# A change to a kernel

A Trainium2 kernel in Tile. Each change is traced through the code before it is run; then its result is given, and at the end why.

## The inputs

From the reference program:

~~~python
D_MODEL = 1024
BATCH = 1
SEQ = 512
DEPTH = 1
CTX_LEN = 256
GRID_W = 64
MIX_W = 2 * D_MODEL
SSD_HEADDIM = 64
SSD_W = 3 * MIX_W // 4
SSD_HEADS = SSD_W // SSD_HEADDIM
SSD_GROUPS = 4
SSD_HPG = SSD_HEADS // SSD_GROUPS
SSD_STATE = 128
SSD_CONV = 5
SSD_CHUNK = 128
CONV_CH = SSD_W + 2 * SSD_GROUPS * SSD_STATE
XBCDT_COLS = CONV_CH + 2 * SSD_HEADS
POOL_W = MIX_W - SSD_W
POOL_WINDOWS = (2, 4, 8, 16)
POOL_GROUPS = len(POOL_WINDOWS)
POOL_GW = POOL_W // POOL_GROUPS
IN_COLS = XBCDT_COLS + SSD_W + POOL_W
N_EXPERTS = 32
TOP_K = 4
D_FF = D_MODEL
SWIGLU_ALPHA = 1.702
SWIGLU_LIMIT = 7.0
MOE_BLOCK = 128
RMS_EPS = 1e-6
kernel_name = "hybrid_ssd_pool_moe_prefix_dit"
_drawn_inputs = setup_inputs
def setup_inputs(seed: int = 0) -> dict:
    key = jax.random.key(seed)
    ks = jax.random.split(key, 25)
    f32 = jnp.float32
    def nrm(k, shape, s):
        return jax.random.normal(k, shape, f32) * s
    dt0 = jnp.exp(jax.random.uniform(ks[10], (DEPTH, 2, SSD_HEADS), f32,
                                     math.log(1e-3), math.log(1e-1)))
    return {
        "x": nrm(ks[0], (BATCH, SEQ, D_MODEL), 1.0),
        "c": nrm(ks[1], (BATCH, D_MODEL), 1.0),
        "ctx": nrm(ks[2], (BATCH, CTX_LEN, D_MODEL), 1.0),
        "c_ctx": nrm(ks[3], (D_MODEL,), 1.0),
        "w_mod": nrm(ks[4], (DEPTH, D_MODEL, 6 * D_MODEL), 0.5 * D_MODEL ** -0.5),
        "b_mod": nrm(ks[5], (DEPTH, 6 * D_MODEL), 0.01),
        "norm1_w": 1.0 + nrm(ks[6], (DEPTH, D_MODEL), 0.02),
        "norm2_w": 1.0 + nrm(ks[7], (DEPTH, D_MODEL), 0.02),
        "w_in": nrm(ks[8], (DEPTH, D_MODEL, IN_COLS), D_MODEL ** -0.5),
        "conv_w": nrm(ks[9], (DEPTH, SSD_CONV, CONV_CH), SSD_CONV ** -0.5),
        "conv_b": nrm(ks[11], (DEPTH, CONV_CH), 0.01),
        "dt_bias": dt0 + jnp.log(-jnp.expm1(-dt0)),
        "a_log": jnp.log(jax.random.uniform(ks[12], (DEPTH, 2, SSD_HEADS), f32, 1.0, 16.0)),
        "d_skip": 1.0 + nrm(ks[13], (DEPTH, SSD_HEADS), 0.1),
        "ssd_norm_w": 1.0 + nrm(ks[14], (DEPTH, SSD_W), 0.02),
        "pool_w": nrm(ks[15], (DEPTH, POOL_GROUPS, POOL_GW, POOL_GW), POOL_GW ** -0.5),
        "pool_scale": 1.0 + nrm(ks[16], (DEPTH, POOL_W), 0.1),
        "w_out": nrm(ks[17], (DEPTH, MIX_W, D_MODEL), MIX_W ** -0.5),
        "router_w": nrm(ks[18], (DEPTH, D_MODEL, N_EXPERTS), D_MODEL ** -0.5),
        "router_b": nrm(ks[19], (DEPTH, N_EXPERTS), 0.01),
        "w1": nrm(ks[20], (DEPTH, N_EXPERTS, D_MODEL, 2 * D_FF), D_MODEL ** -0.5),
        "b1": nrm(ks[21], (DEPTH, N_EXPERTS, 2 * D_FF), 0.01),
        "w2": nrm(ks[22], (DEPTH, N_EXPERTS, D_FF, D_MODEL), D_FF ** -0.5),
        "b2": nrm(ks[23], (DEPTH, N_EXPERTS, D_MODEL), 0.01),
        "final_norm_w": 1.0 + nrm(ks[24], (D_MODEL,), 0.02),
    }
def setup_inputs(seed=0):
    import zlib
    import numpy as np
    out = dict(_drawn_inputs(seed))
    spreads = {}
    factors = {'ctx': 5.267,
     'c_ctx': 4.696,
     'b_mod': 2.959,
     'norm1_w': 4.801,
     'norm2_w': 10.602,
     'conv_b': 22.606,
     'd_skip': 200.0,
     'ssd_norm_w': 17.826,
     'pool_scale': 3.118,
     'router_b': 22.143,
     'b1': 25.575,
     'b2': 64.0,
     'final_norm_w': 22.306}
    for name, (base, spread) in spreads.items():
        noise = np.random.default_rng([zlib.crc32(name.encode()), seed]).standard_normal(out[name].shape)
        drawn = base * np.exp(spread * noise) if base else spread * noise
        out[name] = jnp.asarray(drawn.astype(out[name].dtype))
    for name, factor in factors.items():
        out[name] = (out[name] * factor).astype(out[name].dtype)
    return out
~~~

## The kernel

This version passes the check below. Parts that the changes do not touch are left out, as marked.

~~~python
import numpy as np
import concourse.bass as bass
from concourse import mybir
F32 = mybir.dt.float32
F32R = mybir.dt.float32r
BF16 = mybir.dt.bfloat16
I32 = mybir.dt.int32
U32 = mybir.dt.uint32
AF = mybir.ActivationFunctionType
ALU = mybir.AluOpType
AX = mybir.AxisListType
PSUM = bass.MemoryType.PSUM
DRAM = bass.MemoryType.DRAM
P = 128
D = 1024
KT = D // P
T = 512
# ... lines 18 to 24 left out
GW = HPG * HD
SSD_W = H * HD
COL_B = SSD_W
COL_C = COL_B + G * P
COL_DT = COL_C + G * P
COL_Z = COL_DT + 2 * H
COL_U = COL_Z + SSD_W
E = 32
FF = 1024
EPS = 1e-6
# ... lines 35 to 44 stand in the diff
    parts = {
        "ident": k == l,
        "up": k <= l,
        "ones": np.ones((P, P)),
    }
    cols = np.zeros((P, 16), np.float32)
    cols[:, 0] = np.arange(P)
    cols[:, 1] = T + np.arange(P)
    cols[:, 2] = -(T + np.arange(P))
    cols[:, 3] = np.arange(P) % E
    cols[:, 4] = np.arange(P) + 1
    parts["cols"] = cols
    parts["eid"] = np.broadcast_to(np.arange(E)[None, :], (P, E))
# ... lines 58 to 67 left out
    parts["iota1"] = np.broadcast_to(np.arange(1, P + 1)[None, :], (P, P))
    parts["rankp"] = np.broadcast_to(np.array(RANK)[None, :], (P, E))
    rows = np.zeros((P, 2, P), np.float32)
    rows[:E, 0, :] = np.arange(E)[:, None]
    rows[:E, 1, :] = np.array([sum(c) for c in CAPS])[:, None]
    parts["erow"] = rows[:, 0]
    parts["crow"] = rows[:, 1]
    at = 0
    arrs = []
    CONST["cuts"] = ("lowr", "pool2", "iota1")
    for n, a in parts.items():
        a = np.asarray(a, np.float32)
        CONST[n] = (at, at + a.shape[1])
        at += a.shape[1]
        arrs.append(a)
    return np.ascontiguousarray(np.concatenate(arrs, axis=1))
def mixer_and_moe(tc, a):
    nc = tc.nc
    SC, VE, PO, PE, SP = nc.scalar, nc.vector, nc.gpsimd, nc.tensor, nc.sync
    def c_(name):
        lo, hi = CONST[name]
        i = sum(lo >= c for c in CUTS[1:])
        return cons[i][:, lo - CUTS[i]:hi - CUTS[i]]
    CUTS = [0] + [CONST[n][0] for n in CONST["cuts"]] + [a["consts"].shape[1]]
# ... lines 92 to 106 left out
    def raw_tile(shape):
        return strm.tile(shape, F32, name="raw", tag="raw", bufs=RAW)
    cs_scr = dram.tile([2, NT, 32, P], F32, name="cs_scr")
    mod_scr = dram.tile([4, D], F32, name="mod_scr")
    h2_scr = dram.tile([T, D], F32, name="h2_scr")
    acc_scr = dram.tile([T, D], F32, name="acc_scr")
# ... lines 113 to 116 left out
    def as_rows(src):
        return src.rearrange("o (r p) -> (o r) p", p=P) if len(src.shape) == 2 else \
            src.rearrange("(r p) -> r p", p=P)
    ident = c_("ident")
    SP.dma_start(rows0[0:8, :], as_rows(a["c"]))
    SC.dma_start(ident, a["consts"][:, 0:P])
# ... lines 123 to 127 left out
    at = 0
    for src, n in ((a["norm1_w"], 8), (a["b_mod"][:, 0:2 * D], 16), (a["conv_b"], 20),
                   (a["ssd_norm_w"], 12), (a["pool_scale"], 4)):
        small.append((rows1[at:at + n, :], as_rows(src)))
# ... lines 132 to 138 left out
    TAGS = (("y", 2), ("y", 2), ("act", 1), ("ah", 1), ("xh", 1), ("al", 1), ("xl", 1), ("g2", 1))
    phx = tc.alloc_tile_pool(name="phx", bufs=1, side="right", reuse_waits="tile")
    hx = [phx.tile([P, 2, T], F32R, name=f"hx{i}", tag=t, bufs=n) for i, (t, n) in enumerate(TAGS)]
# ... lines 142 to 144 left out
    def row_of(t, k):
        return t[k // 2][:, k % 2, :] if isinstance(t, list) else t[:, k, :]
# ... lines 147 to 151 left out
    hch = phc.tile([P, KT, TC], F32R, name="hch")
    hcl = phc.tile([P, KT, TC], F32R, name="hcl")
    pst = tc.alloc_tile_pool(name="pst", bufs=1, side="left", reuse_waits="tile")
    xt = pst.tile([P, NT + NTC, D], F32, name="xt")
# ... lines 156 to 158 left out
    PE.transpose(tp0[:, 0:16], rows0, ident[0:16, 0:16])
# ... lines 160 to 163 left out
    sil = cst.tile([P, KT, 2], F32, name="sil")
    VE.tensor_scalar(sil.rearrange("p k two -> p two k"), s2.rearrange("p (two k) -> p two k", two=2),
                     0.5, None, op0=ALU.mult)
    sil4 = cst.tile([P, KT, 4], F32R, name="sil4")
    VE.tensor_copy(sil4[:, :, 0:2], sil)
    VE.tensor_tensor(sil4[:, :, 2:4], sil, sil4[:, :, 0:2].bitcast(F32), op=ALU.subtract)
# ... lines 170 to 172 left out
    def small_vectors():
        tp1 = bank("S")
        PE.transpose(tp1[:, 0:60], rows1, ident[0:60, 0:60])
        VE.tensor_copy(pv1, tp1[:, 0:60])
        tp2 = bank("S")
        PE.transpose(tp2[:, 0:100], rows2, ident[0:100, 0:100])
# ... lines 179 to 183 left out
    def split_weights(r, shape):
        hi = strm.tile(shape, F32R, name="hi", tag="hi", bufs=HLB)
        lo = strm.tile(shape, F32R, name="lo", tag="lo", bufs=HLB)
        SC.activation(hi, r, AF.Copy)
        flip[0] += 1
        e = PO if POOL_EVERY[0] and flip[0] % POOL_EVERY[0] == 0 else VE
        e.tensor_tensor(lo, r, hi.bitcast(F32), op=ALU.subtract)
# ... lines 191 to 193 left out
    for k in range(KT):
        for h in range(2):
            r = raw_tile([P, D])
            wdma = SP.dma_start(r, wm[:, k, h * D:(h + 1) * D])
            hi, lo = split_weights(r, [P, D])
            for i, w in enumerate((hi, lo)):
                for j in range(2):
                    last = PE.matmul(modp[2 * h + j][0:4, :], lhsT=sil4[:, k, :], rhs=w[:, j * T:(j + 1) * T],
                                     start=(k == 0 and i == 0), stop=(k == KT - 1 and i == 1))
# ... lines 203 to 210 left out
    def load_pair(cols, kk):
        if ahead and ahead[0][0] == (cols, kk):
            return ahead.pop(0)[1:]
        r = raw_tile([P, 2, T])
        at = 0
        for col, w in cols:
# ... lines 217 to 227 left out
    then = [[(con[:, P:], con_src[:, P:])], [scan_con], [pool_con, (pw, a["pool_w"].rearrange("o g i f -> i (o g) f"))]]
    with tc.issue_after(last.ins):
# ... lines 230 to 232 left out
    mrow = pst.tile([4, 2 * D], F32, name="mrow")
    for j in range(4):
        if j % 2:
            SC.activation(mrow[:, j * T:(j + 1) * T], modp[j][0:4, :], AF.Copy)
# ... lines 237 to 239 left out
    for j in range(16):
        PE.transpose(mtp[:, 4 * j:4 * j + 4], mrow[:, j * P:(j + 1) * P], ident[0:4, 0:4])
    modv = cst.tile([P, 16, 2], F32, name="modv")
    mparts = mtp[:, 0:64].rearrange("p (j t) -> p j t", t=4)
    VE.tensor_tensor(modv, mparts[:, :, 2:4], pv1[:, 8:24].unsqueeze(2).broadcast_to([P, 16, 2]), op=ALU.add)
    VE.tensor_tensor(modv, modv, mparts[:, :, 0:2], op=ALU.add)
    sc = cst.tile([P, KT, 2], F32, name="sc")
    VE.scalar_tensor_tensor(sc, modv[:, 8:16, :], 1.0,
                            pv1[:, 0:8].unsqueeze(2).broadcast_to([P, KT, 2]),
# ... lines 249 to 259 left out
    for lo, n, which, oh_, ol_ in ((NT, NTC, 1, hch, hcl), (0, NT, 0, hxh, hxl)):
        for k in range(KT):
            tp = bank("S")
# ... lines 263 to 272 left out
    pa = tc.alloc_tile_pool(name="pctx", bufs=1, side="left", reuse_waits="tile")
# ... lines 274 to 278 left out
        hi, lo = load_cols(col)
# ... lines 280 to 285 left out
    def token_major(cols, xh_, xl_, bks):
        for kk in range(KT // 2):
# ... lines 288 to 293 left out
            for i in range(2):
                k = 2 * kk + i
                for c, bk in enumerate(bks):
                    sl = slice(c * P, (c + 1) * P)
# ... lines 298 to 307 left out
    def z_block(j, pool, name):
        js = slice(j * T, (j + 1) * T)
        for c, bk in enumerate(token_major(((COL_Z + j * T, T),), hxh, hxl, [bank("A") for _ in range(NT)])):
# ... lines 311 to 314 left out
        SC.activation(ac, src, AF.Identity, scale=cw[:, 2, ct:ct + 1], bias=cb[:, ct:ct + 1])
# ... lines 316 to 321 left out
        at = pg.tile([P, 2, T], F32, name="at", bufs=3)
# ... lines 323 to 327 left out
        VE.scalar_tensor_tensor(out, tt, 1.0, ac, op0=ALU.add, op1=ALU.mult)
    def to_tokens(src, dst, n):
        tp = bank("S")
# ... lines 331 to 345 left out
    def mod_row(q):
# ... lines 347 to 361 left out
        br = pa.tile([P, D], F32, name="mraw", bufs=3)[0:1, :]
# ... lines 363 to 372 left out
    def ctx_conv(g, ctxp):
        xc = pa.tile([P, NTC, T], F32, name="xc", bufs=2)
        for j2 in range(2):
            tp = bank("S")
# ... lines 377 to 396 left out
            tp = bank("S")
# ... lines 398 to 436 left out
    VE.tensor_tensor(t1, t1, t0, op=ALU.min)
    SC.activation(t1, t1, AF.Exp)
    VE.tensor_scalar(t2, t1, 1.0, None, op0=ALU.add)
# ... lines 440 to 442 left out
    VE.tensor_tensor(t3, t3, t2, op=ALU.mult)
    VE.tensor_tensor(t1, t1, t3, op=ALU.subtract)
    VE.scalar_tensor_tensor(dt, t0, 0.0, t1, op0=ALU.max, op1=ALU.add)
# ... lines 446 to 451 left out
    F, B = slice(0, H), slice(H, 2 * H)
# ... lines 453 to 460 left out
    VE.tensor_tensor(wdec, wdec, dt, op=ALU.mult)
# ... lines 462 to 474 left out
    VE.tensor_tensor(nb, nb, cpv, op=ALU.subtract)
# ... lines 476 to 478 left out
    PE.matmul(cpv, lhsT=c_("ones"), rhs=la[:, 0:NT, :], start=True, stop=True, skip_group_check=True)
# ... lines 480 to 493 left out
    pa = tc.alloc_tile_pool(name="pa", bufs=1, side="left", reuse_waits="tile")
    ssq = cst.tile([P, NT, G], F32, name="ssq")
    grp = {}
    def start_group(g):
        grp[g] = dict(bt=pg.tile([P, T], F32, name="bt", bufs=2),
                      btok=pa.tile([P, NT, P], F32, name="btok", bufs=2),
                      xh=pa.tile([P, NT, GW], F32, name="xh", bufs=2),
# ... lines 501 to 529 left out
    def scan(g, c):
# ... lines 531 to 533 left out
        bt, ctile, xh, sb, sf = q["bt"], q["ctile"], q["xh"], q["sb"], q["sf"]
# ... lines 535 to 539 left out
            row = pa.tile([P, HPG, P], F32, name="row", bufs=ROWB)
# ... lines 541 to 553 left out
        VE.tensor_tensor(m, m, rows[1], op=ALU.add)
# ... lines 555 to 574 left out
        VE.tensor_tensor(ysl, ysl, yc, op=ALU.mult)
        SC.activation(yc, ysl, AF.Square, accum_out=ssq[:, c, g:g + 1])
# ... lines 577 to 582 left out
            ts[3] = pg.tile([P, 4, 2 * P], F32R, name=f"cat{n}03", tag="at", bufs=3)
        with tc.issue_after(newest[0].ins):
            ubk = token_major(((COL_U, T),), hxh, hxl, [bank("A") for _ in range(NT)])
        for c, bk in enumerate(ubk):
# ... lines 587 to 612 left out
    sums = {}
    def out_proj(pr, kks, n=1):
# ... lines 615 to 638 left out
        def wmul(kk, c):
            hi, lo = ws[kk]
            sl = slice(c % 2 * P, (c % 2 + 1) * P)
# ... lines 642 to 699 left out
    for c in range(NT):
# ... lines 701 to 704 left out
        if c % 2 == 0:
            SC.activation(yt[c], yt[c], AF.Copy, scale=rst[:, c:c + 1])
        else:
            VE.tensor_scalar(yt[c], yt[c], rst[:, c:c + 1], None, op0=ALU.mult)
    for pr in range(2):
        cath, catl = cat[pr]
        for k2 in range(6):
            tp = bank("S")
            for i in range(2):
                kk = 2 * k2 + i
                for c in range(2):
                    PE.transpose(tp[:, (2 * i + c) * P:(2 * i + c + 1) * P],
                                 yt[2 * pr + c][:, kk * P:(kk + 1) * P], ident)
            for i in range(2):
                kk = 2 * k2 + i
                w = ssdw[:, kk:kk + 1]
                src = tp[:, i * 2 * P:(i + 1) * 2 * P]
                SC.activation(cath[kk // 4][:, kk % 4, :], src, AF.Copy, scale=w)
                VE.scalar_tensor_tensor(catl[kk // 4][:, kk % 4, :], src, w, cath[kk // 4][:, kk % 4, :].bitcast(F32),
                                        op0=ALU.mult, op1=ALU.subtract)
# ... lines 725 to 729 left out
    late_rows = [phx.tile([P, D], F32, name=n, tag=t, bufs=b) for n, (t, b) in
                 zip(("x10", "x11", "x12", "x13", "g1", "sh2", "sc2", "g2"), TAGS)]
    x1, (g1, sh2, sc2, g2) = late_rows[0:4], late_rows[4:8]
    pc = tc.alloc_tile_pool(name="pc", bufs=1, side="right", reuse_waits="tile")
    lcon = con_tile(pc)
    gate = pc.tile([P, NT, E], F32, name="gate")
# ... lines 736 to 745 left out
    rw = pd.tile([P, KT, E], F32, name="rw")
# ... lines 747 to 755 left out
    PE.transpose(mc[:, 0:16], mrow2, ident[0:16, 0:16])
# ... lines 757 to 759 left out
    for k in range(KT):
        PE.matmul(rbp[0:1, 0:E], lhsT=mcol[:, k:k + 1], rhs=rw[:, k, :], start=(k == 0), stop=(k == KT - 1))
# ... lines 762 to 767 left out
    VE.tensor_tensor(rw, rw, mcol[:, 8:16].unsqueeze(2).broadcast_to([P, KT, E]), op=ALU.mult)
    acc_w = []
    def normed(c):
        h2 = pd.tile([P, D], F32, name="h2", bufs=2)
# ... lines 772 to 780 left out
    def route(c):
        junk = pd.tile([P, D], F32, name="h2", bufs=2)
        SC.activation(junk, x1[c], AF.Square, accum_out=s2s[:, c:c + 1])
        VE.tensor_scalar(s2s[:, c:c + 1], s2s[:, c:c + 1], 1.0 / D, EPS, op0=ALU.mult, op1=ALU.add)
        PO.tensor_tensor(r2s[:, c:c + 1], s2s[:, c:c + 1], halfneg[:, 0:1], op=ALU.pow)
        h2t = pd.tile([P, KT, P], F32, name="h2t", bufs=1)
        for hh in range(2):
            tp = bank("S")
            for k in range(4):
                PE.transpose(tp[:, k * P:(k + 1) * P], x1[c][:, (hh * 4 + k) * P:(hh * 4 + k + 1) * P], ident)
            o = h2t[:, hh * 4:(hh + 1) * 4, :].rearrange("p k t -> p (k t)")
            if hh or c >= H2T:
                SC.activation(o, tp, AF.Copy)
            else:
                VE.tensor_copy(o, tp)
        lg = bank("S")
        for k in range(KT):
            PE.matmul(lg[:, 0:E], lhsT=h2t[:, k, :], rhs=rw[:, k, :], start=(k == 0), stop=(k == KT - 1))
# ... lines 799 to 812 left out
        VE.tensor_tensor(oh, c_("eid").unsqueeze(1).broadcast_to([P, 4, E]),
                         idf.unsqueeze(2).broadcast_to([P, 4, E]), op=ALU.is_equal)
        VE.tensor_reduce(mask[:, c, :], oh.rearrange("p k e -> p e k"), axis=AX.X, op=ALU.add)
        tops[c] = ex, sm, oh
    def gates(c):
# ... lines 818 to 820 left out
        VE.tensor_tensor(oh, oh, ex.unsqueeze(2).broadcast_to([P, 4, E]), op=ALU.mult)
        VE.tensor_reduce(gate[:, c, :], oh.rearrange("p k e -> p e k"), axis=AX.X, op=ALU.add)
    rkm = pc.tile([P, NT, E], F32, name="rkm")
# ... lines 824 to 828 left out
    for c in range(NT):
        VE.tensor_copy(rc_[:, c, 0:1], c_("cols")[:, 0:1])
        VE.memset(rc_[:, c, 1:2], float(c * P))
    VE.memset(rc_[:, :, 2:3], 1.0)
    cols = c_("cols")
    def slot_tokens(ts, n, pool, pre):
        ix = pool.tile([P, n], F32, name=pre + "ix")
        VE.tensor_tensor(ix, ts[:, :, 0], ts[:, :, 1], op=ALU.add)
        VE.scalar_tensor_tensor(ix, ts[:, :, 2], cols[:, 2:3], ix, op0=ALU.mult, op1=ALU.add)
        VE.tensor_scalar(ix, ix, cols[:, 1:2], None, op0=ALU.add)
# ... lines 839 to 847 left out
    def table(c):
# ... lines 849 to 858 left out
        VE.tensor_tensor(hot2, c_("iota1").unsqueeze(1).broadcast_to([P, 2, P]),
                         rkm[:, c, 0:2].unsqueeze(2).broadcast_to([P, 2, P]), op=ALU.is_equal)
        for e in range(2):
            PE.matmul(tab[:, FT + 3 * e:FT + 3 * e + 3], lhsT=hot2[:, e, :], rhs=rc_[:, c, :],
                      start=(c == 0 and e == 0), stop=(c == NT - 1), skip_group_check=True)
# ... lines 864 to 867 left out
        ts = pc.tile([P, 2, 3], F32, name="fts")
        VE.tensor_copy(ts, tab[:, FT:FT + 6].rearrange("p (e s) -> p e s", s=3))
        ix = slot_tokens(ts, 2, pc, "f")
        ixa = pc.tile([P, 2], I32, name="ixa")
        last = VE.tensor_copy(ixa, ix)
        first.append((ixa, last))
        for i in acc_w[2:]:
            tc.add_manual_dep(i.ins, last.ins.name, mybir.DependencyInfo(
                mybir.DependencyClass.Sync, mybir.DependencyReason.DATA), reason="the first rows go ahead")
        lead_in(ixa)
        with tc.issue_after(last.ins):
            slots(c - 1)
            slots(c)
    def slots(c):
# ... lines 882 to 884 left out
        VE.tensor_copy(R[:, :, 0:3], rc_[:, c, :].unsqueeze(1).broadcast_to([P, E, 3]))
        VE.tensor_copy(R[:, :, 3], gate[:, c, :])
        VE.tensor_tensor(gd, gate[:, c, :], R[:, :, 3], op=ALU.subtract)
        VE.tensor_copy(R[:, :, 4], gd)
        VE.tensor_tensor(gd, gd, R[:, :, 4], op=ALU.subtract)
        VE.tensor_copy(R[:, :, 5], gd)
        EB = 8
        for eb in range(E // EB):
            hot = pd.tile([P, EB, P], BF16, name="hot", bufs=2)
            VE.tensor_tensor(hot, c_("iota1").unsqueeze(1).broadcast_to([P, EB, P]),
                             rkm[:, c, eb * EB:(eb + 1) * EB].unsqueeze(2).broadcast_to([P, EB, P]),
                             op=ALU.is_equal)
            for i in range(EB):
                e = eb * EB + i
# ... lines 899 to 915 stand in the diff
    W = 2 * FF
    turn = [0, 0]
    loads = [0]
    own = [(strm, SR)]
    ring = [(pcat, RC)] * 3 + [(strm, SR)] * SR + [(pcat, RC)] * (RC - 3)
    hring = [(strm, "hi", "lo", SH)] * SH + [(pcat, "hl", "hl", 2)]
    def after(i, j, how, why):
# ... lines 923 to 927 left out
    def ring_load(src):
# ... lines 929 to 932 left out
        i = SP.dma_start(r if len(src.shape) == 2 else r.rearrange("p (k n) -> p k n", k=2), src)
# ... lines 934 to 938 left out
    def ring_split(r):
        pool, th, tl, n = hring[turn[1] % len(hring)]
        hi = pool.tile([P, W], F32R, name="hi", tag=th, bufs=n)
        lo = pool.tile([P, W], F32R, name="lo", tag=tl, bufs=n)
        turn[1] += 1
        ia = SC.activation(hi, r, AF.Copy)
        i = VE.tensor_tensor(lo, r, hi.bitcast(F32), op=ALU.subtract)
# ... lines 946 to 955 left out
    def w1_pair(e, kk, h):
        return pair(of_expert(a["w1"][0], e)[:, h * FF:(h + 1) * FF], kk)
    def w2_pair(e, kk):
        return pair(of_expert(a["w2"][0], e), kk)
    def gather(t, col, m):
        PO.indirect_dma_start(out=t[0:m, :], out_offset=None, in_=h2_scr,
                              in_offset=bass.IndirectOffsetOnAxis(ap=col[0:m, :], axis=0),
# ... lines 963 to 968 stand in the diff
            tp = tbank()
            for k in range(4):
                PE.transpose(tp[:, k * P:k * P + m], src[0:m, (h * 4 + k) * P:(h * 4 + k + 1) * P],
                             ident[0:m, 0:m])
            o = hi[:, h * 4:(h + 1) * 4, 0:m]
            v = tp.rearrange("p (k t) -> p k t", k=4)[:, :, 0:m]
            SC.activation(o, v, AF.Copy)
            VE.tensor_tensor(lo[:, h * 4:(h + 1) * 4, 0:m], v, o.bitcast(F32), op=ALU.subtract)
        return hi, lo
    xgs = [pc.tile([P, D], F32, name=f"xg{i}") for i in range(2)]
# ... lines 979 to 981 left out
    def lead_in(ixa):
        for p in range(2):
            gather(xgs[p], ixa[:, p:p + 1], CAPS[p][0])
        for i in range(LEAD):
            lead.append(ring_split(ring_load(w1_piece(0, i))))
        lead.append(transposed(xgs[0], CAPS[0][0], pc, "x", 1, lambda: bank("S")))
    between.update(row_loads())
    for pr in range(2):
        cs_ = (2 * pr, 2 * pr + 1)
        op = out_proj(pr, ks[4 * (pr == 0):], 2)
        for c in cs_:
            for h in range(2):
                hs = slice(h * T, (h + 1) * T)
# ... lines 995 to 1000 left out
    psa = moe(tc, a, c_, cst, psa, psb, phx, pc, pd, g2, b1h, b2h, msum[:, NT - 1, :], gate, rkm, tab, *first[0], table_out,
              acc_scr, halfneg, ring, ring_raw, ring_load, ring_split, w1_piece, w1_pair, w2_pair, gather, transposed, xgs,
              lead)
    pc.release()
# ... lines 1005 to 1012 left out
SELB = 2
# ... lines 1014 to 1040 left out
GLIMIT = float(np.float32(LIMIT / (1.0 + np.exp(-ALPHA * LIMIT))))
def moe(tc, a, c_, cst, psa, psb, phx, pc, pd, g2, b1h, b2h, msum, gate, rkm, tab, ixa, last, table_out, acc_scr, halfneg,
        ring, raw, load, split, w1_piece, w1_pair, w2_pair, gather_, transposed_, xgs, lead):
    nc = tc.nc
    SC, VE, PO, PE, SP = nc.scalar, nc.vector, nc.gpsimd, nc.tensor, nc.sync
    ident = c_("ident")
    cols = c_("cols")
    eid = c_("eid")
    late = tc.issue_after(last.ins)
    late.__enter__()
    ix, gt = table_out(tab, E, pd, "m", pc)
    cp = psb.tile([P, T], F32, name="S", tag="S", bufs=4)
    PE.matmul(cp[:, 0:E], lhsT=c_("ones"), rhs=msum, start=True, stop=True)
    cnt = pc.tile([P, E], F32, name="cnt")
    VE.tensor_copy(cnt, cp[:, 0:E])
    cp = psb.tile([P, T], F32, name="S", tag="S", bufs=4)
    PE.matmul(cp[0:E, 0:1], lhsT=msum, rhs=c_("ones")[:, 0:1], start=True, stop=True)
    cntc = pc.tile([E, 1], F32, name="cntc")
    VE.tensor_copy(cntc, cp[0:E, 0:1])
    pd.release()
    pm = tc.alloc_tile_pool(name="pm", bufs=1, side="right", reuse_waits="tile")
    ring += [(pm, RX)] * RX
# ... lines 1063 to 1066 left out
            return psa.tile([P, 1024], F32, name="A", tag="A", bufs=2)
        return psb.tile([P, 512], F32, name="S", tag="S", bufs=4)
    nx = [0]
    def gathered(col, m):
        nx[0] += 1
        t = xgs[nx[0] % 2]
        if nx[0] > 1:
            gather_(t, col, m)
# ... lines 1075 to 1099 stand in the diff
        g = pm.tile([P, n], F32, name="sg", bufs=SGB)[0:m, :]
        u = pm.tile([P, n], F32, name="su", bufs=SUB)[0:m, :]
        SC.activation(g, v[:, :, 0], AF.Gelu_apprx_sigmoid)
        if plus:
            VE.tensor_scalar(u, v[:, :, 1], plus, 1.0 + LIMIT, op0=ALU.add, op1=ALU.min)
            VE.tensor_scalar(u, u, 1.0 - LIMIT, None, op0=ALU.max)
        else:
            VE.tensor_scalar(u, v[:, :, 1], 1.0 + LIMIT, 1.0 - LIMIT, op0=ALU.min, op1=ALU.max)
        VE.scalar_tensor_tensor(out[0:m, :], g, GLIMIT, u, op0=ALU.min, op1=ALU.mult)
    def finish(banks, m, gcol, icol):
        y = phx.tile([P, D], F32, name="y", bufs=2)
        for h in range(2):
            hs = slice(h * 512, (h + 1) * 512)
            VE.scalar_tensor_tensor(y[0:m, hs], banks[h][0:m, :], gcol[0:m, :], g2[0:m, hs],
                                    op0=ALU.mult, op1=ALU.mult)
        PO.indirect_dma_start(out=acc_scr, out_offset=bass.IndirectOffsetOnAxis(ap=icol[0:m, :], axis=0),
                              in_=y[0:m, :], in_offset=None, bounds_check=T - 1, oob_is_err=False,
                              compute_op=ALU.add)
        return y
    def expert(p):
        if p < 2:
            return p
        return nc.values_load(permi[0][0:1, p:p + 1], engines=[mybir.EngineType.SP], min_val=0, max_val=E - 1)
    def after(i, j, why):
# ... lines 1124 to 1130 stand in the diff
            hi, lo = split(load(w2_pair(e, kk)))
            for i in range(2):
                q = slice(i * D, (i + 1) * D)
# ... lines 1134 to 1144 stand in the diff
            self.at = 0
        def tile(self, shape, dtype, name):
            n = int(np.prod(shape[1:]))
            w = n if dtype != BF16 else n // 2
            if self.at + w > KT * P:
                self.spaces.pop(0)
                self.at = 0
            v = self.spaces[0][0:shape[0], self.at:self.at + w]
            self.at += w
            if dtype == BF16:
                v = v.bitcast(BF16)
            axes = "abcd"[:len(shape) - 1]
            return v.rearrange(f"p ({' '.join(axes)}) -> p {' '.join(axes)}", **dict(zip(axes[1:], shape[2:]))) \
                if len(shape) > 2 else v
    def extra_table(sel, base, pool, pre):
        w = pool.tile([P, NT, E], F32, name=pre + "w")
        col = pool.tile([P, 2, NT], F32, name=pre + "col")
        for i, src in enumerate((rkm, gate)):
            VE.tensor_tensor(w, src, sel.unsqueeze(1).broadcast_to([P, NT, E]), op=ALU.mult)
            VE.tensor_reduce(col[:, i, :], w, axis=AX.X, op=ALU.add)
        VE.tensor_scalar(col[:, 0, :], col[:, 0, :], base, None, op0=ALU.subtract)
        R1 = pool.tile([P, NT, 1, 6], BF16, name=pre + "R")
        for c in range(NT):
            VE.tensor_copy(R1[:, c, :, 0], cols[:, 0:1])
            VE.memset(R1[:, c, :, 1], float(c * P))
# ... lines 1170 to 1173 left out
        VE.tensor_tensor(d, g_, R1[:, :, 0, 3], op=ALU.subtract)
        VE.tensor_copy(R1[:, :, 0, 4], d)
        VE.tensor_tensor(d, d, R1[:, :, 0, 4], op=ALU.subtract)
        VE.tensor_copy(R1[:, :, 0, 5], d)
        o1 = pool.tile([P, NT, P], BF16, name=pre + "o")
        for c in range(NT):
            VE.tensor_scalar(o1[:, c, :], c_("iota1"), col[:, 0, c:c + 1], None, op0=ALU.is_equal)
# ... lines 1181 to 1191 left out
    selm, permi, ixi, gtp, ev, evi, novi, ix2, gt2 = ([] for _ in range(9))
    def order():
# ... lines 1194 to 1198 left out
        sc_ = float(2 * E)
        VE.scalar_tensor_tensor(key, cnt[0:E, :], sc_, eid[0:E, :], op0=ALU.mult, op1=ALU.subtract)
        VE.tensor_scalar(key[:, 0:2], eid[0:E, 0:2], -1.0, -sc_, op0=ALU.mult, op1=ALU.add)
        VE.scalar_tensor_tensor(kc, cntc, sc_, cols[0:E, 0:1], op0=ALU.mult, op1=ALU.subtract)
        VE.tensor_scalar(kc[0:2, :], cols[0:2, 0:1], -1.0, -sc_, op0=ALU.mult, op1=ALU.add)
        VE.tensor_scalar(key, key, kc[:, 0:1], None, op0=ALU.is_gt)
        VE.tensor_reduce(rank, key, axis=AX.X, op=ALU.add)
        VE.tensor_scalar(M, c_("rankp")[0:E, :], rank[:, 0:1], None, op0=ALU.is_equal)
        bt_ = bank("T")
        PE.matmul(bt_[:, 0:E], lhsT=c_("erow")[0:E, :], rhs=M, start=True, stop=True)
        perm = pc.tile([P, E], F32, name="perm")
        VE.tensor_copy(perm, bt_[:, 0:E])
        permi.append(pc.tile([P, E], I32, name="permi"))
        VE.tensor_copy(permi[0], perm)
        selm.append(pc.tile([P, E], F32, name="selm"))
        VE.tensor_scalar(selm[0], perm, cols[:, 3:4], None, op0=ALU.is_equal)
        def transposed_small(src, rows, n):
            tp = bank("T")
            PE.transpose(tp[0:n, 0:rows], src, ident[0:rows, 0:rows])
            o = ar.tile([n, rows], F32, name="sm")
            VE.tensor_copy(o, tp[0:n, 0:rows])
            return o
        def placed(src, lhs, name, dt_):
            bt_ = bank("T")
            PE.matmul(bt_[:, 0:E], lhsT=lhs, rhs=src, start=True, stop=True)
            o = pc.tile([P, E], dt_, name=name)
            VE.tensor_copy(o, bt_[:, 0:E])
            return o
        ixi.append(placed(M, transposed_small(ix, P, E), "ixi", I32))
        gtp.append(placed(M, transposed_small(gt, P, E), "gtp", F32))
        cape = placed(transposed_small(M, E, E), c_("crow")[0:E, :], "cape", F32)
        big = ar.tile([P, E], F32, name="selx")
        VE.tensor_scalar(big, eid, perm[:, MID:MID + 1], None, op0=ALU.is_equal)
        base1 = pc.tile([P, 1], F32, name="base1")
        VE.memset(base1, float(CAPS[MID][0]))
        o1, R1 = extra_table(big, base1[:, 0:1], ar, "o")
        i2, g2_ = extra_out(o1, R1, bank("T"), pc, "x")
        ix2.append(i2)
        gt2.append(g2_)
        over = ar.tile([P, E], F32, name="over")
        VE.tensor_tensor(over, cnt, cape, op=ALU.subtract)
# ... lines 1240 to 1242 left out
        for b in range(NB):
            VE.tensor_scalar(fl[:, b, :], over, float(P * b), None, op0=ALU.is_gt)
            VE.tensor_scalar(bj[:, b, :], cape, float(P * b), None, op0=ALU.add)
        VE.tensor_copy(ej, eid.unsqueeze(1).broadcast_to([P, NB, E]))
# ... lines 1247 to 1250 left out
        VE.tensor_tensor_scan(pos, flf, zer, 0.0, op0=ALU.add, op1=ALU.add)
        VE.tensor_tensor(pos, pos, flf, op=ALU.mult)
        nov = ar.tile([P, 1], F32, name="nov")
        VE.tensor_reduce(nov, flf, axis=AX.X, op=ALU.add)
        novi.append(pc.tile([P, 2], I32, name="novi"))
# ... lines 1256 to 1258 left out
        for i, t in enumerate((ej, bj)):
            VE.scalar_tensor_tensor(zer, pos, cols[:, 4:5], t.rearrange("p b e -> p (b e)"),
                                    op0=ALU.is_equal, op1=ALU.mult, accum_out=evc[:, i:i + 1])
        evd = ar.tile([P, 2, NS], F32, name="evd")
        for i in range(2):
            VE.tensor_scalar(evd[:, i, :], ident[:, 0:NS], evc[:, i:i + 1], None, op0=ALU.mult)
        ep = bank("T")
        PE.matmul(ep[:, 0:2 * NS], lhsT=c_("ones"), rhs=evd.rearrange("p i s -> p (i s)"), start=True, stop=True)
        ev.append(pc.tile([P, 2, NS], F32, name="ev"))
        VE.tensor_copy(ev[0], ep[:, 0:2 * NS].rearrange("p (i s) -> p i s", i=2))
        evi.append(pc.tile([P, NS], I32, name="evi"))
        VE.tensor_copy(evi[0], ev[0][:, 0, :])
    def next_x(p):
        if p >= E:
            return None
        m = CAPS[p][0]
# ... lines 1275 to 1281 stand in the diff
        if p != MID:
            x = nxt
            two = [bank("B") for _ in range(2)]
            bks = [b for t in two for b in halves(t)]
# ... lines 1286 to 1310 stand in the diff
                    hi, lo = split(load(w1_pair(e, kk, h)))
                    for i in range(2):
# ... lines 1313 to 1327 stand in the diff
    p, [(act, m, gcol, icol)], sl = pend
    tok = pc.tile([P, 1], F32, name="tok")
    VE.tensor_copy(tok, icol)
    spare = {}
    def half(dt_=F32):
        if not spare.get(dt_):
            t = raw()
            t = t if dt_ is F32 else t.bitcast(dt_)
            spare[dt_] = [t[:, 0:D], t[:, D:]]
        return spare[dt_].pop(0)
    marks = half(F32R)
    place = marks[:, 0:NT * P].rearrange("p (c t) -> p c t", c=NT)
    unit = marks[:, NT * P:(NT + 1) * P]
    for c in range(NT):
        VE.tensor_scalar(place[:, c, :], c_("iota1"), float(c * P - 1), tok[:, 0:1], op0=ALU.add, op1=ALU.is_equal)
    VE.tensor_copy(unit, ident)
    bk = [bank("C") for _ in range(2)]
    for kk in range(KT // 2):
# ... lines 1346 to 1351 stand in the diff
        SP.dma_start(tot[c], acc_scr[c * P:(c + 1) * P, :])
    def others(c):
        sums.append(halves(bank("B")) if c < 2 else [bank("C") for _ in range(2)])
        parts = [(ident, tot[c])]
        if c not in WHOLE:
            hi, lo = [half(F32R) for _ in range(2)]
            x = SC.activation(hi, tot[c], AF.Copy)
            if c >= NT - LATE_HI:
                after(x, last, "the last rows go ahead")
            (PO if c in TOTP else VE).tensor_tensor(lo, tot[c], hi.bitcast(F32), op=ALU.subtract)
            parts = [(unit, hi), (unit, lo)]
        for j in range(2):
            for i, (u, v) in enumerate(parts):
# ... lines 1365 to 1371 stand in the diff
        v, h_, l_ = [t[0:m, j * 512:(j + 1) * 512] for t in (y, yh, yl)]
        last = SC.activation(h_, v, AF.Copy)
        VE.tensor_tensor(l_, v, h_.bitcast(F32), op=ALU.subtract)
    for c in range(NT - LATE_HI, NT):
        others(c)
    i = None
    for c in range(NT):
        for j in range(2):
            for t in (yh, yl):
                x = PE.matmul(sums[c][j], lhsT=place[0:m, c, :], rhs=t[0:m, j * 512:(j + 1) * 512], start=False,
                              stop=(t is yl))
                if i is not None and CHAIN:
# ... lines 1384 to 1387 left out
    for c in range(NT):
        o = phx.tile([P, D], F32, name="y", tag="y", bufs=2)
        for j in range(2):
            SC.activation(o[:, j * 512:(j + 1) * 512], sums[c][j], AF.Square, scale=D ** -0.5,
# ... lines 1392 to 1394 left out
        for j in range(2):
            hs = slice(j * 512, (j + 1) * 512)
# ... lines 1397 to 1400 left out
    with tc.For_i(0, nf, 1) as _:
        with tc.For_i(0, nv, 1) as s:
# ... lines 1403 to 1405 left out
            es = pm.tile([P, 2], F32, name="es")
            VE.tensor_copy(es[:, 0:1], ev[0][:, 0, bass.ds(s, 1)])
            VE.tensor_copy(es[:, 1:2], ev[0][:, 1, bass.ds(s, 1)])
            sel = ar.tile([P, E], F32, name="osel")
            VE.tensor_scalar(sel, eid, es[:, 0:1], None, op0=ALU.is_equal)
            o1, R1 = extra_table(sel, es[:, 1:2], ar, "o")
            ii, gg = extra_out(o1, R1, bank("C"), pm, "o")
            x = gathered(ii[:, 0:1], P)
            two = [bank("B") for _ in range(2)]
            bks = [b for t in two for b in halves(t)]
            for k in range(KT):
                hi, lo = split(load(w1_piece(esp, k)))
                prod(bks, P, x, k, hi, lo, k == KT - 1)
# ... lines 1419 to 1422 left out
            for h in range(2):
                v = hb[:, h * 1024:(h + 1) * 1024]
                VE.tensor_tensor(v, two[h], brow[:, h * 1024:(h + 1) * 1024], op=ALU.add)
# ... lines 1426 to 1428 left out
            bks = C("o", [(aT, P, gg, ii[:, 0:1])])[0]
# ... lines 1430 to 1432 left out
            for j in range(2):
                VE.tensor_tensor(hb[:, j * 512:(j + 1) * 512], bks[j], brow[:, j * 512:(j + 1) * 512], op=ALU.add)
# ... lines 1435 to 1438 left out
        for c in range(NT):
            t = half()
            SP.dma_start(t, acc_scr[c * P:(c + 1) * P, :])
            o = phx.tile([P, D], F32, name="y", bufs=2)
            SC.activation(o, t, AF.Square, accum_out=sst[:, c:c + 1])
            VE.tensor_scalar(sst[:, c:c + 1], sst[:, c:c + 1], 1.0 / D, EPS, op0=ALU.mult, op1=ALU.add)
# ... lines 1445 to 1447 left out
    pm.release()
# ... lines 1449 to 1452 left out
def kernel(**inputs):
# ... lines 1454 to 1458 left out
    for name in _INS + ["consts"]:
        v = constants() if name == "consts" else np.ascontiguousarray(inputs[name])
        arrays[f"in_{name}_dram"] = v
        args[name] = nc.dram_tensor(f"in_{name}_dram", v.shape, mybir.dt.from_np(v.dtype), kind="ExternalInput").ap()
    args["out"] = nc.dram_tensor("out_0_dram", (1, T, D), F32, kind="ExternalOutput").ap()
# ... lines 1464 to 1467 left out
~~~

## The check

Each version is built for the chip and then run in the instruction-level simulator with its race detector on. The run must end, and the outputs must be finite and agree with the reference within bounds. A version can fail by a data race, a semaphore race, a deadlock, NaN or inf, wrong values, a read of memory that it has not written, or a refusal by the build. The simulator fills memory that was never written with NaN and refuses most reads of bytes that still belong to an earlier tile. Tile gives a tile its slot at its first write; tiles of one tag take their slots in the order in which the code first writes them, while other ready work may be reordered; a deadlock over slots is found when the kernel is built.

## Change 1, to the kernel above

~~~diff
--- before.py
+++ after.py
@@ -35,10 +35,12 @@
 WINDOWS = (2, 4, 8, 16)
 GRID = 64
 CONST = {}
-MID = 14
-RANK = [30, 31] + list(range(1, 13)) + [0] + list(range(13, 30))
-CAPS = [(128,), (128,)] + [(128,)] * 4 + [(112,)] * 4 + [(96,)] * 4 + [(128, 96)] + \
-    [(80,)] * 5 + [(72,)] * 6 + [(56,)] * 6
+LT = 64
+MID = 16
+RANK = [30, 31] + [1, 15, 2, 16, 3, 17, 4, 18, 5, 19, 6, 20, 7, 21, 0, 22, 8, 23, 9, 24, 10, 25, 11, 26, 12, 27, 13, 28,
+                   14, 29]
+CAPS = [(128,), (128,)] + [(LT,) if r > 14 else (128, LT) if r == 0 else (128,) if r < 5 else (112,) if r < 9 else
+                           (96,) if r < 13 else (80,) for r in RANK[2:]]
 def constants():
     k = np.arange(P)[:, None]
     l = np.arange(P)[None, :]
@@ -899,17 +901,17 @@
                 PE.matmul(tab[:, e * 6:(e + 1) * 6], lhsT=hot[:, i, :], rhs=R[:, e, :],
                           start=False, stop=(c == NT - 1), skip_group_check=True)
     b1h = pc.tile([P, D], F32R, name="b1h")
-    b2h = pc.tile([2 * E, D], F32R, name="b2h")
+    b2h = pc.tile([P, D], F32R, name="b2h")
     def load_biases():
         for dst, src in ((b1h, a["b1"][0]), (b2h, a["b2"][0])):
-            n = dst.shape[0]
+            n = P if dst is b1h else 2 * E
             br = ring_raw()[:, 0:D]
             for i in range(n // E):
                 SP.dma_start(br[i * E:(i + 1) * E, :], src[:, i // 2 * D:(i // 2 + 1) * D])
             if dst is b1h:
                 odd = br.rearrange("p (n two) -> p n two", two=2)[:, :, 1]
                 VE.tensor_scalar(odd, odd, 1.0, None, op0=ALU.add)
-            SC.activation(dst, br[0:n, :], AF.Copy)
+            SC.activation(dst[0:n, :], br[0:n, :], AF.Copy)
             for i in range(1, n // E, 2):
                 q = slice(i * E, (i + 1) * E)
                 VE.tensor_tensor(dst[q, :], br[q, :], dst[q, :].bitcast(F32), op=ALU.subtract)
@@ -963,6 +965,15 @@
                               bounds_check=T - 1, oob_is_err=False)
         return t
     def transposed(src, m, pool, name, bufs, tbank):
+        if m == LT:
+            both = pool.tile([P, KT, 2, LT], F32R, name=name + "h", tag=name + "h", bufs=bufs)
+            tp = tbank()
+            for k in range(KT):
+                PE.transpose(tp[:, k * LT:(k + 1) * LT], src[0:LT, k * P:(k + 1) * P], ident[0:LT, 0:LT])
+            v = tp.rearrange("p (k t) -> p k t", k=KT)
+            SC.activation(both[:, :, 0, :], v, AF.Copy)
+            VE.tensor_tensor(both[:, :, 1, :], v, both[:, :, 0, :].bitcast(F32), op=ALU.subtract)
+            return (both.rearrange("p k i t -> p k (i t)"),)
         hi = pool.tile([P, KT, P], F32R, name=name + "h", tag=name + "h", bufs=bufs)
         lo = pool.tile([P, KT, P], F32R, name=name + "l", tag=name + "l", bufs=bufs)
         for h in range(2):
@@ -1075,25 +1086,54 @@
         return transposed(t, m, "x", 1, (pc, phx)[nx[0] % 2])
     def transposed(src, m, name, bufs, pool=None):
         return transposed_(src, m, pool or phx, name, bufs, lambda: bank("T"))
+    slt = pm.tile([P, 4, LT], F32R, name="slt")
+    B1, B2, REST = (0, 2), 1, 3
+    VE.memset(slt.bitcast(F32), 0.0)
+    for i in (B2, REST):
+        VE.tensor_copy(slt[LT:P, i, :], ident[LT:P, LT:P])
     def selector(p):
-        sl = pm.tile([P, P], F32R, name="sel", bufs=SELB)
+        if CAPS[p][-1] == LT:
+            SC.activation(slt[0:LT, 0:2, :], selm[0][0:LT, p:p + 1].unsqueeze(2).broadcast_to([LT, 2, LT]), AF.Copy)
+            SC.activation(slt[LT:P, 2, :], selm[0][LT:P, p:p + 1].broadcast_to([LT, LT]), AF.Copy)
+            if len(CAPS[p]) == 1:
+                return True
+        sw = pm.tile([P, P], F32R, name="sel", bufs=SELB)
         if p < 2:
-            VE.tensor_scalar(sl, cols[:, 3:4].broadcast_to([P, P]), float(p), None, op0=ALU.is_equal)
+            VE.tensor_scalar(sw, cols[:, 3:4].broadcast_to([P, P]), float(p), None, op0=ALU.is_equal)
         else:
-            VE.tensor_copy(sl, selm[0][:, p:p + 1].broadcast_to([P, P]))
-        return sl
+            VE.tensor_copy(sw, selm[0][:, p:p + 1].broadcast_to([P, P]))
+        return sw
     def halves(t):
         return [t[:, 0:512], t[:, 512:1024]]
-    def bias_mm(banks, m, sl, src, h=0):
+    def rest(banks):
+        if len(banks) == 1:
+            SC.activation(b2h[LT:P, :], banks[0][LT:P, :], AF.Copy)
+        else:
+            for j, bk in enumerate(banks):
+                SC.activation(b2h[LT:P, j * 512:(j + 1) * 512], bk[LT:P, :], AF.Copy)
+    def bias1(t, m, sl, h):
         q = slice(2 * E * h, 2 * E * (h + 1))
+        for j, bk in enumerate(halves(t)):
+            js = slice(j * 512, (j + 1) * 512)
+            if m == LT:
+                for i, b in ((B1[h], b1h), (REST, b2h)):
+                    PE.matmul(bk[0:m, :], lhsT=slt[:, i, :], rhs=b[:, js], start=False, stop=True, skip_group_check=True)
+            else:
+                PE.matmul(bk[0:m, :], lhsT=sl[q, 0:m], rhs=b1h[q, js], start=False, stop=True)
+    def bias2(banks, m, sl):
         for j, bk in enumerate(banks):
-            PE.matmul(bk[0:m, :], lhsT=sl[q, 0:m], rhs=src[q, j * 512:(j + 1) * 512], start=False, stop=True)
+            js = slice(j * 512, (j + 1) * 512)
+            if m == LT:
+                PE.matmul(bk[0:m, :], lhsT=slt[:, B2, :], rhs=b2h[:, js], start=False, stop=True, skip_group_check=True)
+            else:
+                PE.matmul(bk[0:m, :], lhsT=sl[0:2 * E, 0:m], rhs=b2h[0:2 * E, js], start=False, stop=True)
     def prod(banks, m, x, k, hi, lo, last=False):
-        xh, xl = x
-        for i, (u, v) in enumerate(((xh, hi), (xl, hi), (xh, lo))):
+        n = P if m == LT else m
+        ps = ((x[0], hi), (x[0], lo)) if m == LT else ((x[0], hi), (x[1], hi), (x[0], lo))
+        for i, (u, v) in enumerate(ps):
             for j, bk in enumerate(banks):
-                PE.matmul(bk[0:m, :], lhsT=u[:, k, 0:m], rhs=v[:, j * 512:(j + 1) * 512], start=(k == 0 and i == 0),
-                          stop=(last and i == 2))
+                PE.matmul(bk[0:n, :], lhsT=u[:, k, 0:n], rhs=v[:, j * 512:(j + 1) * 512], start=(k == 0 and i == 0),
+                          stop=((last or m == LT and k == KT - 1) and v is lo))
     def swiglu(t, m, out, plus=0.0):
         v = t[0:m, :].rearrange("p (n two) -> p n two", two=2)
         n = 512
@@ -1124,7 +1164,7 @@
         tc.add_manual_dep(i.ins, j.ins.name, mybir.DependencyInfo(
             mybir.DependencyClass.NoSync, mybir.DependencyReason.DATA), reason=why)
     ids = {}
-    def C(p, blocks, sl=None):
+    def C(p, blocks, sl=None, hooks=()):
         e = ids[p]
         bks = [[bank("C") for _ in range(2)] if i == 0 else halves(bank("B")) for i in range(len(blocks))]
         for kk in range(KT // 2):
@@ -1134,11 +1174,18 @@
                 k = 2 * kk + i
                 for (act, m, gcol, icol), bk in zip(blocks, bks):
                     prod(bk, m, act, k, hi[:, q], lo[:, q], sl is None and k == KT - 1)
+            for f in hooks[kk:kk + 1]:
+                f()
+        if sl is None:
+            return bks
         for (act, m, gcol, icol), bk in zip(blocks, bks):
-            if sl is not None:
-                bias_mm(bk, m, sl, b2h)
+            if m == LT:
+                rest(bk)
+        def end():
+            for (act, m, gcol, icol), bk in zip(blocks, bks):
+                bias2(bk, m, sl)
                 finish(bk, m, gcol, icol)
-        return bks
+        return end
     class Arena:
         def __init__(self):
             self.spaces = [phx.tile([P, KT * P], F32, name="arena", tag=t, bufs=1) for t in ("ah", "al")]
@@ -1275,7 +1322,7 @@
         return gathered(ixa[:, p:p + 1] if p < 2 else ixi[0][:, p:p + 1], m)
     nxt = lead[LEAD]
     late.__exit__(None, None, None)
-    pend = None
+    pend = end = None
     for p in range(E):
         e = ids[p] = expert(p)
         m = CAPS[p][0]
@@ -1286,25 +1333,39 @@
             for k in range(KT):
                 hi, lo = lead[k] if p == 0 and k < LEAD else split(load(w1_piece(e, k)))
                 prod(bks, m, x, k, hi, lo)
+                if k == 0 and end is not None:
+                    end()
+                    end = None
                 if k == 2:
                     nxt = next_x(p + 1)
                 if p == 0 and k == ORDER_AT:
                     order()
             sl = selector(p)
-            for h in range(2):
-                bias_mm(halves(two[h]), m, sl, b1h, h)
             act = phx.tile([P, FF], F32, name="act", bufs=1)
-            for h in range(2):
+            def first_half(h):
+                bias1(two[h], m, sl, h)
                 swiglu(two[h], m, act[:, h * 512:(h + 1) * 512])
-            if pend is not None:
-                C(*pend)
+            def then():
+                first_half(0)
+                rest([two[1]])
+            if m == LT:
+                rest([two[0]])
+                if pend is not None:
+                    end = C(*pend, [then, lambda: first_half(1)])
+                else:
+                    then()
+                    first_half(1)
+            else:
+                for h in range(2):
+                    first_half(h)
+                if pend is not None:
+                    end = C(*pend)
             aT = transposed(act, m, "a", 1)
             pend = (p, [(aT, m, gtp[0][:, p:p + 1], ixi[0][:, p:p + 1])], sl)
         else:
             ms = CAPS[p]
             xs = [nxt, gathered(ix2[0][:, 0:1], ms[1])]
             acts = [phx.tile([P, FF], F32, name="act", bufs=1), phx.tile([P, FF], F32, name="act2", tag="y", bufs=2)]
-            sl = selector(p)
             for h in range(2):
                 two = [bank("B") for _ in range(2)]
                 for kk in range(KT // 2):
@@ -1313,15 +1374,21 @@
                         q = slice(i * FF, (i + 1) * FF)
                         for j in range(2):
                             prod(halves(two[j]), ms[j], xs[j], 2 * kk + i, hi[:, q], lo[:, q])
+                    if h == 0 and kk == 1:
+                        end()
+                        end = C(*pend)
+                    if h == 0 and kk == 2:
+                        end()
+                if h == 0:
+                    sl = selector(p)
+                rest([two[1]])
                 for i in range(2):
-                    bias_mm(halves(two[i]), ms[i], sl, b1h, h)
+                    bias1(two[i], ms[i], sl, h)
                     swiglu(two[i], ms[i], acts[i][:, h * 512:(h + 1) * 512])
-                if h == 0 and pend is not None:
-                    C(*pend)
             aT0 = transposed(acts[0], ms[0], "a", 1)
             aT1 = transposed(acts[1], ms[1], "x", 1, (pc, phx)[nx[0] % 2])
-            C(p, [(aT0, ms[0], gtp[0][:, p:p + 1], ixi[0][:, p:p + 1]), (aT1, ms[1], gt2[0], ix2[0][:, 0:1])], sl)
-            pend = None
+            C(p, [(aT0, ms[0], gtp[0][:, p:p + 1], ixi[0][:, p:p + 1]), (aT1, ms[1], gt2[0], ix2[0][:, 0:1])], sl)()
+            pend = end = None
             nxt = next_x(p + 1)
     fw = xgs[nx[0] % 2]
     SP.dma_start(fw, a["final_norm_w"].partition_broadcast(P))
@@ -1346,6 +1413,8 @@
         hi, lo = split(load(w2_pair(ids[p], kk)))
         for i in range(2):
             prod(bk, m, act, 2 * kk + i, hi[:, i * D:(i + 1) * D], lo[:, i * D:(i + 1) * D])
+        if kk == 0:
+            end()
     tot, sums = [], []
     for c in range(NT):
         tot.append(half())
@@ -1365,7 +1434,9 @@
                 PE.matmul(sums[c][j], lhsT=u, rhs=v[:, j * 512:(j + 1) * 512], start=(i == 0), stop=False)
     for c in range(NT - LATE_HI):
         others(c)
-    bias_mm(bk, m, sl, b2h)
+    if m == LT:
+        rest(bk)
+    bias2(bk, m, sl)
     y = finish(bk, m, gcol, icol)
     yh, yl = [half(F32R) for _ in range(2)]
     for j in range(2):
~~~

### Trace

1. Hunks in order.
- Constants: `LT = 64`, `MID = 16`, new `RANK` and `CAPS`.
- `b2h` becomes `[P, D]`, and its loader fills rows 0:64 only.
- `transposed` gets a 64-row form: one F32R tile `[P, KT, 2, LT]` and one `tbank()`.
- `slt` `[P, 4, LT]` is new in `pm`. `selector` may write it. `rest`, `bias1` and `bias2` replace `bias_mm`, and `prod` widens to 128 columns for m == 64.
- `C` takes hooks and returns a deferred `end`.
- The regular expert loop, the MID branch and the tail are reordered around `end`.

2. Do the constants agree? `RANK[2:]` interleaves 1,15,2,16,...,7,21,0,22,8,23,...,14,29, so index 16 is rank 0 and matches `MID`. `CAPS[16]` is (128, 64). Odd p from 3 to 31 have rank ≥ 15 and so cap 64; index 15 has rank 21 and 17 has rank 22. Even p have 128, 112, 96 or 80. All 32 ranks appear once. `crow` and `base1` read `CAPS`, so tokens beyond 64 go to the overflow table. `NS` and `NB` are in left-out lines.

3. The 64-row `transposed`: eight transposes of [64,128] fill `tp[:, k*64:(k+1)*64]`, 512 fp32, exactly one bank. ACT writes hi into `[:, :, 0, :]` and VE the difference into `[:, :, 1, :]`. The merged view is contiguous: columns 0:64 hi, 64:128 lo. Its 4096 bytes per partition equal the old `ah`/`xh` tile. It returns a 1-tuple, and `prod` uses only `x[0]` for m == LT.

4. `prod` with m = 64: n = 128, so rows 0:64 get xh·(hi+lo) and rows 64:128 get xl·(hi+lo). Start falls at k = 0, i = 0; stop falls at k = 7 on `v is lo`, which is the parameter object itself. Later bias matmuls write `bk[0:64]` with `start=False` and `skip_group_check=True`. The written bits are set there, and ACT reads do not clear them, so these matmuls add.

5. Does the fold add the right rows? `slt` is zeroed, then slots 1 and 3 get `ident[64:128, 64:128]` on rows 64:128. `selector` fills slots 0 and 1 on rows 0:64 and slot 2 on rows 64:128. For h = 0, slot 0 selects b1h rows 0:64 and zero elsewhere; for h = 1, slot 2 selects rows 64:128. Slot 3 adds b2h rows 64:128 to output rows 0:64, row t from row 64+t. Slot 1 does b2 bias and fold together. Rounding the rest to F32R touches only the already small lo product.

6. Is b2h[64:128] ever read unwritten? Every 64-row `bias1` follows `rest([two[0]])` or `rest([two[1]])`, and every 64-row `bias2` follows `rest(bk)` in `C` or the tail. Wider blocks read `b2h[0:2 * E]` only.

7. Can b2h's lower half be overwritten early? Trip p = 3 (64): `rest([two[0]])`, then C(2), whose kk = 0 hook runs `first_half(0)` and then `rest([two[1]])`; kk = 1 runs `first_half(1)`. C(2) has m = 128 and writes no rest. Trip p = 4: after its own wide first halves, C(3) calls `rest(bk)`. Trip p = 5: `end()` at k = 0 reads it, before `rest([two[0]])` of 5. The order holds through alternation.

8. `slt` has one buffer. selector(3) writes it, its last reader is the end of C(3) at p = 5, k = 0, and selector(5) comes after that loop. selector(4) is wide and does not touch it. Tile orders the write after those reads.

9. The `sel` tag with `SELB = 2`: at selector(2), sl0 was last read by `end()` at k = 0 of p = 2 and sl1 is pending, so two are enough. Wide ones later are even sparser.

10. MID, p = 16: `end` is C(14)'s, from iteration 15. At h = 0, kk = 1, `end()` runs, then `C(*pend)` for 15 with its `rest`; kk = 2 calls its end. Only then come selector(16) and `rest([two[1]])`, so neither slt nor b2h is overwritten early. selector(16) writes both slt and `sw`, as length is 2. `bias1(two[0], 128, ...)` uses `sw`. The final `C(...)()` closes; its second block passes two banks to `rest`, handled by the else arm. `pend = end = None`; p = 17 takes `then(); first_half(1)`.

11. `act2` shares tag `y`. Its tile() call precedes the two `finish` calls, but its first write is swiglu after them. Slots are given at first write, so y(14), y(15), act2 use two slots in turn without a cycle.

12. PSUM slots: B has two tiles of two banks, S four. Deferred C holds two S banks; transposes take one or two more. At MID `end()` frees two before C(15) takes two. In the tail, `bk` plus C(30)'s banks make four until `end()` at kk = 0; the first `others` follow. B tiles of p+1 wait for the last uses of p's, issued before p+1. No cycle appears.

13. Same-bank access: ACT reads rows 64:128 while the b1 matmul into rows 0:64 need not wait for b2h. These are different quadrants, which the Trainium skill's PSUM page measures as collision-free; Tile also serializes same-bank pairs. `rest` reads a two-bank tile on ACT, legal in form.

14. Tail: p = 31 is 64 rows, `end` is C(30)'s. After `others`, `rest(bk)` and `bias2` follow in order. `place[0:m]`, `y[0:m]` use 64 rows. The overflow loop calls `C("o", ...)` with sl None and gets `bks` back, so `[0]` still works; m = 128 there keeps the 3-product path and `last`.

15. Are new operands legal? Starts at partition 64 match input and output. Broadcast `[64,1,1]` to `[64,2,64]` is valid. `VE.memset(slt.bitcast(F32), 0.0)` feeds F32R matmul reads with bytes written as F32; whether a build check objects, the Trainium skill does not say. Zeros are exact in any case. `slt` adds 1 KiB per partition, and b2h adds none, since fewer partitions still reserve all 128. The full space sum cannot be formed from printed lines.

16. Could junk contaminate through the fold? Zero times a junk row matters only if NaN or inf. Unused slots keep earlier `xgs` rows, first gathered at 128 rows for both tiles; the earlier transposes mix those rows in the same way, so nothing new enters.

17. Weighing: no fault followed to failure. The riskiest new access is the single b2h lower half shared by first-layer and deferred second-layer folds, closed by `if k == 0 and end is not None: end()` ahead of `rest([two[0]])`. Residual risk is the F32 memset of an F32R tile, space, and the hidden overflow sizes. The forecast is that it will pass.

Verdict before the run: it passes the check (chance of passing: 77 in 100).

### Result

The version passed the check. It also gave the right result on a Trainium2 chip.

## Why change 1 passed

A near version failed with a data race:

~~~text
PsumBankConflict: PSUM bank conflict (core 0): PE WRITE(A_5979) and the earlier PE WRITE(A_5979) both use PSUM bank 0, partitions 0-31, and nothing orders them: the earlier instruction is PE instruction #2952 and engine PE is only synchronized with PE instructions through #2941. PSUM collision: two Tensor Engine matmuls from different row tiles (stationary operands at SBUF partitions 0 and 64, tiling mode 64x128) write the same PSUM bank quadrant (partitions 0-63 and 0-63) without ordering. The PE array runs different row tiles of one tiling mode concurrently; on trn2 this is NRT error 1004 (PSUM_COLLISION) at 4 or more fp32 columns per matmul and silently wrong sums at 1-2 columns.
[cut]
~~~

From that version to this one (the hunks that bear on the fault; 4 others are left out):

~~~diff
--- before.py
+++ after.py
@@ -1087,14 +1087,15 @@
     def transposed(src, m, name, bufs, pool=None):
         return transposed_(src, m, pool or phx, name, bufs, lambda: bank("T"))
-    slt = [pm.tile([P, P], F32R, name=f"slt{i}") for i in range(2)]
-    for t in slt:
-        VE.tensor_copy(t[LT:P, LT:P], ident[LT:P, LT:P])
+    slt = pm.tile([P, 4, LT], F32R, name="slt")
+    B1, B2, REST = (0, 2), 1, 3
+    VE.memset(slt.bitcast(F32), 0.0)
+    for i in (B2, REST):
+        VE.tensor_copy(slt[LT:P, i, :], ident[LT:P, LT:P])
     def selector(p):
         if CAPS[p][-1] == LT:
-            sl = slt[p % 2]
-            SC.activation(sl[0:LT, :], selm[0][0:LT, p:p + 1].broadcast_to([LT, P]), AF.Copy)
-            SC.activation(sl[LT:P, 0:LT], selm[0][LT:P, p:p + 1].broadcast_to([LT, LT]), AF.Copy)
+            SC.activation(slt[0:LT, 0:2, :], selm[0][0:LT, p:p + 1].unsqueeze(2).broadcast_to([LT, 2, LT]), AF.Copy)
+            SC.activation(slt[LT:P, 2, :], selm[0][LT:P, p:p + 1].broadcast_to([LT, LT]), AF.Copy)
             if len(CAPS[p]) == 1:
-                return sl, sl
+                return True
         sw = pm.tile([P, P], F32R, name="sel", bufs=SELB)
         if p < 2:
@@ -1115,17 +1116,16 @@
         for j, bk in enumerate(halves(t)):
             js = slice(j * 512, (j + 1) * 512)
-            PE.matmul(bk[0:m, :], lhsT=sl[m == LT][q, 0:m], rhs=b1h[q, js], start=False, stop=True,
-                      skip_group_check=(m == LT))
             if m == LT:
-                PE.matmul(bk[0:m, :], lhsT=sl[1][LT:P, LT:P], rhs=b2h[LT:P, js], start=False, stop=True,
-                          skip_group_check=True)
+                for i, b in ((B1[h], b1h), (REST, b2h)):
+                    PE.matmul(bk[0:m, :], lhsT=slt[:, i, :], rhs=b[:, js], start=False, stop=True, skip_group_check=True)
+            else:
+                PE.matmul(bk[0:m, :], lhsT=sl[q, 0:m], rhs=b1h[q, js], start=False, stop=True)
     def bias2(banks, m, sl):
         for j, bk in enumerate(banks):
             js = slice(j * 512, (j + 1) * 512)
             if m == LT:
-                PE.matmul(bk[0:m, :], lhsT=sl[1][:, LT:P], rhs=b2h[:, js], start=False, stop=True,
-                          skip_group_check=True)
+                PE.matmul(bk[0:m, :], lhsT=slt[:, B2, :], rhs=b2h[:, js], start=False, stop=True, skip_group_check=True)
             else:
-                PE.matmul(bk[0:m, :], lhsT=sl[0][0:2 * E, 0:m], rhs=b2h[0:2 * E, js], start=False, stop=True)
+                PE.matmul(bk[0:m, :], lhsT=sl[0:2 * E, 0:m], rhs=b2h[0:2 * E, js], start=False, stop=True)
     def prod(banks, m, x, k, hi, lo, last=False):
         n = P if m == LT else m
~~~

The change could most easily have broken where a 64-row block adds two extra products into one bank: the bias from `b1h` and the folded rows from `b2h`. In the near version, for h = 0, `bias1` used `lhsT=sl[m == LT][q, 0:m]` on rows 0:64. It was followed by `lhsT=sl[1][LT:P, LT:P]` on rows 64:128. Both wrote `bk[0:m, :]`.

The message names stationary operands at partitions 0 and 64, mode 64x128, one PE-written tile, and nothing ordering them. That is likely this h = 0 pair; for h = 1 both operands start at 64. The message and the Trainium skill's PSUM page give the same rule: matmuls from different row tiles must not write one bank quadrant at the same time.

The passing version issues `lhsT=slt[:, i, :], rhs=b[:, js]`, which spans all 128 rows, so neither product is a 64-row tile. `VE.memset(slt.bitcast(F32), 0.0)` keeps the sum right: the rows that are not wanted multiply by zero.

Wider blocks still use `sl[q, 0:m]`. There each tile gets one such row range, because h = 0 and h = 1 go to different tiles. This version passed in the simulator and separately gave the right result on a chip.

The trace in hindsight. The forecast was right, but the deciding hazard was never asked about. Step 5 came nearest: "slot 0 selects b1h rows 0:64 and zero elsewhere". It used the full-height `slt` for the arithmetic only, not for which PE row tiles write the bank. Step 13 weighed ACT against PE in one bank and left PE against PE untested; its "Tile also serializes same-bank pairs" does not hold for two PE instructions, which get no more than queue order. So step 17 named the sharing of `b2h` as the riskiest access.

Recounted, the caps, 4096 bytes, 1 KiB, slot counts and fold rows hold; The result settles the doubts of step 15 for this build: the F32 memset of the F32R tile was accepted and space sufficed. It also settles the overflow sizes of step 2 for the tested input. Step 12 rests partly on the left-out lines of `bank`.

To carry over. When a change adds partial-height matmuls into one accumulating bank, compare the start partitions and heights of their stationary operands: different row tiles of one tiling mode must not write one bank quadrant without ordering; full-height operands with zeroed unused rows avoid it.
